# A change to a kernel

A Trainium2 kernel in raw Bass. Each change is traced through the code before it is run; then its result is given, and at the end why.

## The inputs

From the reference program:

~~~python
D_MODEL = 1024
BATCH = 1
SEQ = 256
DEPTH = 2
DEC_BATCH = 8
DEC_SEQ = 8
PAST_LEN = 2048
PAGE_SIZE = 128
GM_WIDTH = 1024
GM_GROUPS = 4
GM_GROUP_DIM = GM_WIDTH // GM_GROUPS
GM_CHUNK = 128
HG_HEADS = 8
HG_DK = 128
HG_DV = 128
HG_WIDTH = HG_HEADS * HG_DK
HG_CHUNK = 64
D_FF = 2816
N_EXPERTS = 8
TOP_K = 2
D_FF_EXPERT = 2816
N_DENSE = (DEPTH + 1) // 2
N_MOE = DEPTH // 2
IN_COLS = 2 * GM_WIDTH + 4 * HG_WIDTH + 2 * D_MODEL
EPS = 1e-6
kernel_name = "hybrid_gmlp_hgrn2_decoder_step"
_drawn_inputs = setup_inputs
def setup_inputs(seed: int = 0) -> dict:
    key = jax.random.key(seed)
    ks = jax.random.split(key, 40)
    nrm = lambda k, shape, s: jax.random.normal(k, shape, jnp.float32) * s
    d = D_MODEL
    return {
        "x_prompt": nrm(ks[0], (BATCH, SEQ, d), 1.0),
        "x_sample": nrm(ks[1], (DEC_BATCH, DEC_SEQ, d), 1.0),
        "c_prompt": nrm(ks[2], (BATCH, d), 1.0),
        "c_sample": nrm(ks[3], (DEC_BATCH, d), 1.0),
        "state_hgrn": nrm(ks[4], (DEPTH, DEC_BATCH, HG_HEADS, HG_DK, HG_DV), 0.5),
        "w_in": nrm(ks[5], (DEPTH, d, IN_COLS), d ** -0.5),
        "gm_ln_w": 1.0 + nrm(ks[6], (DEPTH, GM_WIDTH), 0.02),
        "gm_ln_b": nrm(ks[7], (DEPTH, GM_WIDTH), 0.02),
        "gm_ws": nrm(ks[8], (DEPTH, GM_GROUPS, GM_CHUNK, GM_CHUNK), GM_CHUNK ** -0.5),
        "gm_bs": 1.0 + nrm(ks[9], (DEPTH, GM_GROUPS, GM_CHUNK), 0.02),
        "hg_lb_raw": nrm(ks[10], (DEPTH, HG_WIDTH), 0.5),
        "hg_norm_w": 1.0 + nrm(ks[11], (DEPTH, HG_DV), 0.02),
        "w_branch_a": nrm(ks[12], (DEPTH, GM_WIDTH, d), GM_WIDTH ** -0.5),
        "w_branch_b": nrm(ks[13], (DEPTH, HG_WIDTH, d), HG_WIDTH ** -0.5),
        "w_out": nrm(ks[14], (DEPTH, d, d), d ** -0.5),
        "w_ada": nrm(ks[15], (DEPTH, d, 6 * d), 0.5 * d ** -0.5),
        "b_ada": nrm(ks[16], (DEPTH, 6 * d), 0.02),
        "norm_pre_mix": 1.0 + nrm(ks[17], (DEPTH, d), 0.02),
        "norm_post_mix": 1.0 + nrm(ks[18], (DEPTH, d), 0.02),
        "norm_pre_ffn": 1.0 + nrm(ks[19], (DEPTH, d), 0.02),
        "norm_post_ffn": 1.0 + nrm(ks[20], (DEPTH, d), 0.02),
        "w_ffn_gate": nrm(ks[21], (N_DENSE, d, D_FF), d ** -0.5),
        "w_ffn_up": nrm(ks[22], (N_DENSE, d, D_FF), d ** -0.5),
        "w_ffn_down": nrm(ks[23], (N_DENSE, D_FF, d), D_FF ** -0.5),
        "w_router": nrm(ks[24], (N_MOE, d, N_EXPERTS), d ** -0.5),
        "b_router": nrm(ks[25], (N_MOE, N_EXPERTS), 0.01),
        "w_exp_gate": nrm(ks[26], (N_MOE, N_EXPERTS, d, D_FF_EXPERT), d ** -0.5),
        "w_exp_up": nrm(ks[27], (N_MOE, N_EXPERTS, d, D_FF_EXPERT), d ** -0.5),
        "w_exp_down": nrm(ks[28], (N_MOE, N_EXPERTS, D_FF_EXPERT, d), D_FF_EXPERT ** -0.5),
    }
def setup_inputs(seed=0):
    import zlib
    import numpy as np
    out = dict(_drawn_inputs(seed))
    spreads = {}
    factors = {'gm_ln_w': 7.736,
     'gm_ln_b': 8.885,
     'gm_bs': 10.394,
     'hg_norm_w': 3.793,
     'norm_post_mix': 2.731,
     'norm_post_ffn': 3.095,
     'b_router': 2.852}
    for name, (base, spread) in spreads.items():
        noise = np.random.default_rng([zlib.crc32(name.encode()), seed]).standard_normal(out[name].shape)
        drawn = base * np.exp(spread * noise) if base else spread * noise
        out[name] = __import__('jax').numpy.asarray(drawn.astype(out[name].dtype))
    for name, factor in factors.items():
        out[name] = (out[name] * factor).astype(out[name].dtype)
    return out
~~~

## The kernel

This version passes the check below. Parts that the changes do not touch are left out, as marked.

~~~python
from contextlib import ExitStack
import numpy as np
import concourse.bass as bass
from concourse import mybir
F32 = mybir.dt.float32
F32R = mybir.dt.float32r
I32 = mybir.dt.int32
U8 = mybir.dt.uint8
U32 = mybir.dt.uint32
ALU = mybir.AluOpType
ACT = mybir.ActivationFunctionType
AX = mybir.AxisListType
P = 128
D = 1024
KD = D // P
TP = 256
NS, LS = 8, 8
TS = NS * LS
T = TP + TS
SEQS = 1 + NS
TT = 3
# ... lines 22 to 24 left out
KF = FF // P
NE = 8
DEPTH = 2
EPS = 1e-6
CW = 256
LEVELS = [1, 2, 4, 8, 16, 32, 64]
ADA_TILES = 6 * KD
EXTRA = 4
JOBS = NE + EXTRA
GROUPS = [(0, 512), (1024, 512), (2048, 384)]
GPAIRS = KD * len(GROUPS)
PAIRS = GPAIRS + KF // 2
HI_RING, RAW_RING = 5, 7
TQ = T // 4
AHEAD = 2
# ... lines 40 to 52 left out
SIDE, JAUX = side_units()
assert JAUX % 2 == 0
FILLS = {28: 0, 30: 1}
HM_TILES = (2, 0, 1)
HM_BANKS = ((4, 5, 6), (2, 1, 4))
TABLE_PAIRS = {17: 0, 20: 1, 22: 2, 25: 3, 28: 4}
# ... lines 59 to 64 stand in the diff
TURNED = {tile_at(k)[0]: s for units in SIDE.values() for s, what, k in units if what == "turn"}
PARTS = ["f", "q", "v", "i", "u", "g", "A", "ga", "gb", "B", "O"]
COL = {"u": 0, "v": 1024, "q": 2048, "f": 3072, "i": 4096, "g": 5120, "ga": 6144, "gb": 7168}
RIDES = {("ga", 0): [(0, "o", 0), (9, "norm", 0)],
         ("ga", 1): [(0, "o", 1), (4, "within", 0), (9, "norm", 1)],
         ("ga", 2): [(0, "o", 2), (8, "read", 0), (9, "norm", 2), (11, "back", 0), (13, "step", 0), (15, "step", 1)],
# ... lines 71 to 88 left out
SH1, SC1, G1, SH2, SC2, G2 = range(6)
# ... lines 90 to 93 left out
UW = 4 * CW
RAW_UNITS, HI_UNITS = 9, 5
# ... lines 96 to 152 left out
    def next(self, sem):
        self.n[id(sem)] = self.n.get(id(sem), 0) + 1
        self.eng.wait_ge(sem, self.n[id(sem)])
# ... lines 156 to 159 left out
    def step(self, ins, sem):
        ins.then_inc(sem, 1)
        self.next(sem)
def build(nc, a, out):
    ctx = ExitStack()
    with ctx:
        sems = {}
        def sem(name):
            if name not in sems:
                sems[name] = ctx.enter_context(nc.semaphore(name))
            return sems[name]
        low = (nc.sbuf_base + 31) // 32 * 32
        def at(name, shape, dt, offset):
            return nc.alloc_sbuf_tensor_at(name, shape, dt, offset=low + offset, align_bytes=16)
        RING = 0
        O_X = 73728
        O_H1 = O_X + 10240
# ... lines 177 to 181 left out
        O_I = O_K + 10240
        O_V = O_I + 12288
        O_A = O_V + 12288
# ... lines 185 to 196 left out
        X = at("x", [P, KD, T], F32, O_X)
# ... lines 198 to 222 left out
        PAUSE_O = [[O_I, O_I + 4096, O_I + 8192, O_V, O_F, O_F + 4096, O_F + 8192, O_V + 4096],
                   [O_H1, O_H1 + 4096, O_H1 + HLB, O_H1 + HLB + 4096, O_H2, O_H2 + 4096, O_H2 + HLB, O_H2 + HLB + 4096]]
        PAUSE = [[at(f"pause{s}_{n}", [P, UW], F32, at_) for n, at_ in enumerate(PAUSE_O[s])] for s in range(2)]
        SA = at("sa", [P, KD, T], F32, O_A)
# ... lines 227 to 231 left out
        XTM = at("xtm", [P, TT, D], F32, O_I)
# ... lines 233 to 242 left out
        O_R = RING + 8 * D * RAW_RING
# ... lines 244 to 250 left out
        YEL = at("yel", [P, D], F32R, O_R + 6656)
        YEH = at("yeh", [P, D], F32R, O_R + 10752)
        PTS = at("pts", [P, T], F32R, O_R + 14848)
# ... lines 254 to 259 stand in the diff
        S1 = at("s1", [P, TT, NE], F32, R0 + 320)
        S2 = at("s2", [P, TT, NE], F32, R0 + 416)
        SEL = at("sel", [P, TT, NE], F32, R0 + 512)
        WT = at("wt", [P, TT, NE], F32, R0 + 608)
        PR = at("pr", [P, TT, 4], F32, R0 + 704)
# ... lines 265 to 272 left out
        XI = at("xi", [1, 8], I32, R0 + 1824)
        XF = at("xf", [P, 8], F32, R0 + 1856)
        o = O_M
        CF = at("cf", [P, C_N], F32, o)
        CSF = at("csf", [P, KD, SEQS], F32, o + 7952)
        ROOT1 = at("root1", [P, 1], F32, o + 8288)
        EPST = at("epst", [P, 1], F32, o + 8304)
        MARK = at("mark", [P, 35], F32, o + 18656)
        CM = at("cm", [P, 8, P], U8, o + 2112)
        ONESR = at("ones", [P, P], F32R, o + 3136)
        ONES = ONESR[:, :].bitcast(F32)
# ... lines 284 to 290 left out
        AM = at("am", [P, KD, SEQS], F32, o + 12512)
        LB = at("lb", [P, DEPTH, KD], F32, o + 12800)
        OML = at("oml", [P, DEPTH, KD], F32, o + 12864)
        LT = at("lt", [P, 3, KD], F32, o + 12928)
# ... lines 295 to 305 left out
        PS = ctx.enter_context(nc.psum_tensor("ps", [P, 8, 512], F32))
        ident = CF[:, C_ID:C_ID + P]
        wide = {}
        for l in range(DEPTH):
            for p in PARTS:
                src = {"A": a["w_branch_a"], "B": a["w_branch_b"], "O": a["w_out"]}.get(p, a["w_in"])
                wide[l, p] = (src[l].rearrange("(k p) n -> p k n", p=P), COL.get(p, 0))
        ada_src = [a["w_ada"][l].rearrange("(k p) n -> p k n", p=P) for l in range(DEPTH)]
        gate_src = a["w_ffn_gate"][0].rearrange("(k p) n -> p k n", p=P)
# ... lines 315 to 320 stand in the diff
        ada_made, rows_out, turned = sem("ada_made"), sem("rows_out"), sem("turned")
        aux_in, aux_out = sem("aux_in"), sem("aux_out")
        sq_made, sq_used, ms_made, std_made = sem("sq_made"), sem("sq_used"), sem("ms_made"), sem("std_made")
        dve_step = sem("dve_step")
        x_ready = sem("x_ready")
# ... lines 326 to 328 left out
        gate_out, prod_made, y_made = sem("gate_out"), sem("prod_made"), sem("y_made")
# ... lines 330 to 335 stand in the diff
        def hm_unit(i, h):
# ... lines 337 to 350 left out
        def _(sp):
# ... lines 352 to 355 left out
            def load_unit(n):
                kind, what = UNITS[n]
                if kind == "ada":
                    g, k = what
                    l, part = ADA_GROUPS[g]
                    src = ada_src[l][:, k:k + 1, part * D:(part + 1) * D]
                else:
                    c, part = what
                    if GU_BASE <= c < DOWN_BASE:
                        i, j = (c - GU_BASE) // 2, (c - GU_BASE) % 2
                        src = (gate_src, up_src)[j][:, 4 * part:4 * part + 4, i * CW:(i + 1) * CW]
                    elif DOWN_BASE <= c < DOWN_BASE + 4:
                        k = c - DOWN_BASE
                        src = down_src[:, 4 * part:min(4 * part + 4, KF), k * CW:(k + 1) * CW]
                    else:
                        l = 0 if c < GU_BASE else 1
# ... lines 372 to 382 stand in the diff
                    first = last[s] + RAW_UNITS - 1
                    if n == first and s != 1:
                        sp.wait_ge(sem("on_made"), s // 2 + 1)
# ... lines 386 to 388 left out
            def load_job(job, e, first=False):
# ... lines 390 to 392 left out
                for n in range(PAIRS):
                    if not (first and n < RAW_RING):
                        sp.wait_ge(m_used, job * PAIRS + (n - RAW_RING + 1))
                    for j in range(2):
                        if n < GPAIRS:
                            (c0, w), k = GROUPS[n // KD], n % KD
                            src = (g, u)[j][:, k:k + 1, c0:c0 + 2 * w]
                        else:
                            w, kf = 512, 2 * (n - GPAIRS) + j
                            src = d[:, kf:kf + 1, :]
                        sp.dma_start(MRAW[:, n % RAW_RING, 2 * w * j:2 * w * (j + 1)].unsqueeze(1),
                                     src).then_inc(m_raw[n % RAW_RING], 16)
                    if first and n == RAW_RING - 1:
                        for i, t in enumerate(HM_TILES):
                            rows = P if t < 2 else TS
                            sp.wait_ge(sem("hm0_out"), i + 1)
                            sp.wait_ge(sem("hm1_out"), i + 1)
                            sp.dma_start(HD[1 + P * t:1 + P * t + rows, :], HMF[0:rows, t, :]).then_inc(hd_stored, 16)
            sp.wait_ge(unit_used, len(UNITS))
            sp.wait_ge(psum_out, CHUNKS)
            load_job(0, 0, first=True)
            with sp.Fori(1, NE) as job:
                load_job(job, job)
            sp.wait_ge(sem("routed"), 1)
            extra = sp.value_load(XI[0:1, 4:5], min_val=0, max_val=EXTRA)
            with sp.Fori(0, EXTRA) as k:
# ... lines 419 to 432 stand in the diff
            V = nc.vector
# ... lines 434 to 456 left out
            def pause_turned(s):
                modulation(PAUSE_GROUPS[s])
# ... lines 459 to 466 left out
            def st(ins):
                see.step(ins, dve_step)
# ... lines 469 to 483 left out
            def seq(m):
                return m[:, :, 1:SEQS].unsqueeze(3).broadcast_to([P, m.shape[1], NS, LS])
            def samples(t):
                return t[:, :, TP:T].rearrange("p k (s t) -> p k s t", s=NS)
# ... lines 488 to 533 left out
            def gate_dve(l, w, kind):
                g = mod_tile(l, kind)
                dve.wait_ge(ada_made, made_group(l, kind))
                see.step(V.tensor_tensor(AM[:, :, :], MOD[:, g:g + KD, :],
                                         VEC[:, 1, w + 8 * l:w + 8 * l + 8].unsqueeze(2).broadcast_to([P, KD, SEQS]),
                                         ALU.mult), sem("gate_made"))
            def gated(d):
                return see.note(V.tensor_scalar(SA[:, d, 0:TP], SA[:, d, 0:TP], AM[:, d, 0:1], None, ALU.mult), dve_step)
# ... lines 542 to 549 left out
            def post_norm_dve(c=None):
                rb = rstd_dve(4)
                made = []
                for q in range(5):
                    s, p = slice(2 * q, 2 * q + 2), slice(2 * q - 2, 2 * q)
                    if q == 3 and c is not None:
                        dve.wait_ge(psum_out, c + 1)
                        dve.wait_ge(dve_step, gated_samples(3))
                    if q < 4:
                        made.append(see.note(V.tensor_tensor(SA[:, s, :], SA[:, s, :], over_k(rb, 2),
                                                             ALU.mult), dve_step))
                    if q:
                        dve.wait_ge(dve_step, made[q - 1])
                        V.tensor_tensor(X[:, p, :], X[:, p, :], SA[:, p, :], ALU.add).then_inc(x_ready, 2)
                        see.n[id(x_ready)] = see.n.get(id(x_ready), 0) + 2
# ... lines 565 to 585 left out
                            LT[:, 2:3, :].broadcast_to([P, 2, KD]), ALU.subtract).then_inc(sem("lb_shifted"), 1)
# ... lines 587 to 613 left out
            see.next(sem("lb_exp"))
# ... lines 615 to 945 left out
            def m_lo_part(job, n):
                w = 4 * GROUPS[n % PAIRS // KD][1] if n % PAIRS < GPAIRS else 2 * D
                dve.wait_ge(m_hi, job * PAIRS + (n + 1))
                V.tensor_tensor(MLO[:, n % RAW_RING, 0:w], MRAW[:, n % RAW_RING, 0:w],
                                MHI[:, n % HI_RING, 0:w].bitcast(F32), ALU.subtract).then_inc(m_lo, 1)
# ... lines 951 to 964 left out
                V.tensor_copy(*hm_unit(i, 0)).then_inc(sem("hm0_out"), 1)
# ... lines 966 to 989 left out
            see.next(sem("top_exp"))
# ... lines 991 to 996 left out
            see.next(sem("pos_in"))
# ... lines 998 to 1005 left out
            st(V.memset(WJ[:, :, JOBS:], 0.0))
# ... lines 1007 to 1021 stand in the diff
                else:
                    st(V.tensor_copy(XF[:, 4:5], CNT[:, 5, NE - 1:NE]))
                    V.tensor_copy(XI[0:1, 0:5], XF[0:1, 0:5]).then_inc(sem("routed"), 1)
                    see.next(sem("routed"))
# ... lines 1026 to 1051 left out
            def extra_weights():
                n = [P, EXTRA, TT, NE]
                st(V.tensor_tensor(JT[:, :, :, :], WT[:, :, :].unsqueeze(1).broadcast_to(n),
                                   OH[:, 0].unsqueeze(2).broadcast_to(n), ALU.mult))
                st(V.tensor_reduce(JR[:, :, :], JT[:, :, :, :], AX.X, ALU.add))
                V.tensor_copy(WJ[:, :, NE:NE + EXTRA].rearrange("p t k -> p k t"), JR[:, :, :])
                st(V.tensor_tensor(OH[:, 2], OH[:, 0], CF[:, C_IOTA8:C_IOTA8 + 8].unsqueeze(1).broadcast_to([P, EXTRA, NE]),
# ... lines 1059 to 1064 stand in the diff
                        for i in range(2):
                            dve.wait_ge(gate_out, job * 6 + (2 * (p // KD) + i + 1))
                            if i == 0:
                                dve.wait_ge(m_tile, job * 9 + (3 * (p // KD) + 2))
                            else:
                                dve.wait_ge(m_used, job * PAIRS + (p + 1))
# ... lines 1071 to 1073 left out
                    if p == PAIRS - 1:
                        for h in range(2):
                            dve.wait_ge(y_hi, job * 2 + (h + 1))
                            ins = V.scalar_tensor_tensor(YEL[:, 512 * h:512 * h + 512], PS[:, DOWN_BANKS[h], :], SW[:, 0:1],
# ... lines 1078 to 1085 stand in the diff
                        dve.wait_ge(y_made, job + 1)
                        V.tensor_copy(SW[:, :], IW[:, 0:1])
                    if p - 1 in FILLS:
                        low_fill(FILLS[p - 1], job * 2 + (2 + FILLS[p - 1]))
                    for s, what, k in SIDE[p]:
                        bank = 4 + s % 2
                        if what == "combine":
                            dve.wait_ge(m_aux_in, job * JAUX + (s + 1))
                            V.tensor_tensor(SA[:, k, :], SA[:, k, :], PS[:, bank, 0:T], ALU.add)\
                                .then_inc(m_aux_out, 1)
                        elif what == "turn":
                            f0, nf = tile_at(k)
                            dve.wait_ge(gt_hi, job * 6 + (k + 1))
                            V.tensor_tensor(GTL[:, f0:f0 + nf, :],
                                            PS[:, bank, 0:nf * P].rearrange("p (k n) -> p k n", k=nf),
                                            GTH[:, f0:f0 + nf, :].bitcast(F32), ALU.subtract)\
                                .then_inc(m_aux_out, 1)
# ... lines 1103 to 1105 left out
                        else:
                            dve.wait_ge(m_aux_in, job * JAUX + (s + 1))
                            V.tensor_copy(IW[:, :], PS[:, bank, 0:2]).then_inc(m_aux_out, 1)
                            dve.wait_ge(m_aux_out, job * JAUX + (AHEAD + s + 1))
# ... lines 1110 to 1118 left out
            extra = dve.value_load(XI[0:1, 4:5], min_val=0, max_val=EXTRA)
            with dve.Fori(0, EXTRA) as k:
                with dve.If(k < extra):
                    job_dve(k + NE)
# ... lines 1123 to 1145 stand in the diff
            A = nc.scalar
            made_hi = [0]
            def hi_until(n):
# ... lines 1149 to 1155 stand in the diff
                    made_hi[0] += 1
            def rows_done(at_):
                if at_ in ROWS_AT and ROWS_AT[at_][1] == KD - 2:
                    act.wait_ge(unit_used, ROWS_AT[at_][2] + 2)
                    A.activation(ROWS[:, :], PS[:, 7, 0:CW], ACT.Copy).then_inc(rows_out, 1)
# ... lines 1161 to 1163 left out
            nsq = [0]
            def square(src):
                if nsq[0] >= 4:
                    act.wait_ge(sq_used, nsq[0] - 3)
                A.activation(square_slot(nsq[0]), src, ACT.Square).then_inc(sq_made, 1)
                nsq[0] += 1
            def root_heads():
                act.wait_ge(sq_used, nsq[0])
                A.activation(RST[:, 0:P], PS[:, 6, 0:P], ACT.Sqrt, bias=EPST[:, 0:1], scale=1.0 / P).then_inc(std_made, 1)
            def root_quarters():
                act.wait_ge(sq_used, nsq[0])
                A.activation(RST[:, 0:TQ], PS[:, 6, 0:TQ], ACT.Sqrt, bias=EPST[:, 0:1], scale=1.0 / D).then_inc(std_made, 1)
            def out_chunk(c, k):
# ... lines 1177 to 1184 left out
                else:
                    see.next(sem("gate_made"))
                    root_quarters()
                    for m in range(2):
                        A.activation(SA[:, 2 * k + m, 0:TP], PS[:, 2 * j + m, 0:TP], ACT.Copy,
                                     scale=AM[:, 2 * k + m, 0:1])
# ... lines 1191 to 1202 left out
            def pre_norm_act(l, shift, parts):
                sh = mod_tile(l, shift)
                for d in range(KD):
                    if parts is not None and d % 4 == 0:
                        see.next(sem("hs_made"))
                        A.activation(v3(parts)[:, d:d + 4, TP:T], HT[:, d:d + 4, TP:T], ACT.Copy)\
                            .then_inc(sem("h_hi"), 1)
                    see.next(sem("xr_made"))
# ... lines 1211 to 1213 left out
                    else:
                        A.activation(v3(parts)[:, d, 0:TP], HT[:, d, 0:TP], ACT.Identity, bias=MOD[:, sh + d, 0:1])\
                            .then_inc(sem("h_hi"), 1)
            def v3(t):
# ... lines 1218 to 1239 stand in the diff
                    hi_until(i + 1)
                see.next(sem("hs_made"))
                A.activation(v3(H1H)[:, 2 * i:2 * i + 2, TP:T], HT[:, 2 * i:2 * i + 2, TP:T], ACT.Copy)\
                    .then_inc(sem("h_hi"), 1)
                for d in range(2 * i, 2 * i + 2):
# ... lines 1245 to 1250 stand in the diff
                    pre_norm_act(l, SH1, H1H)
                    pause_rows(1)
                def banks(j):
                    return PS[:, 2 * j:2 * j + 2, 0:T]
                def plain(dst, func, scale=1.0):
                    def one(c, j, n):
                        act.wait_ge(unit_used, ENDS[c])
                        A.activation(dst[:, 2 * n:2 * n + 2, :], banks(j), func, scale=scale).then_inc(psum_out, 1)
                        hi_next(c)
                    return one
                def gates(c, j, n):
                    act.wait_ge(unit_used, ENDS[c])
# ... lines 1263 to 1265 left out
                def mixed_tiles(n):
                    m = LEVELS[n]
                    act.wait_ge(sem("level_made"), 8 * l + n + 1)
                    for t in range(2):
                        src, dst = (x_.rearrange("p h (b two i) -> p h b two i", two=2, i=m)[:, :, :, t]
# ... lines 1271 to 1395 left out
            def m_hi_part(job, n):
                w = 4 * GROUPS[n % PAIRS // KD][1] if n % PAIRS < GPAIRS else 2 * D
                act.wait_ge(m_raw[n % RAW_RING], job * (32 * (PAIRS // RAW_RING)) + 32 * (n // RAW_RING + 1))
                if n >= HI_RING:
                    act.wait_ge(m_used, job * PAIRS + (n - HI_RING + 1))
                A.activation(MHI[:, n % HI_RING, 0:w], MRAW[:, n % RAW_RING, 0:w], ACT.Copy).then_inc(m_hi, 1)
            def gathered(k, number):
                act.wait_ge(xe_in, number + 1)
                A.activation(XEH[:, 4 * k:4 * k + 4, :],
                             PS[:, FILL_BANKS[k], :].rearrange("p (k n) -> p k n", k=4), ACT.Copy).then_inc(xe_hi, 1)
            for i in range(TT):
                act.wait_ge(sem("hm_in"), TT + i + 1)
                A.activation(*hm_unit(i, 1), ACT.Copy).then_inc(sem("hm1_out"), 1)
            pause_rows(2)
            see.next(sem("top_made"))
# ... lines 1411 to 1421 stand in the diff
                        w = GROUPS[p // KD][1]
# ... lines 1423 to 1426 left out
                    if p == PAIRS - 1:
                        act.wait_ge(m_used, job * PAIRS + PAIRS)
# ... lines 1429 to 1436 stand in the diff
                            f0, nf = tile_at(k)
                            act.wait_ge(m_aux_in, job * JAUX + (s + 1))
                            A.activation(GTH[:, f0:f0 + nf, :],
                                         PS[:, 4 + s % 2, 0:nf * P].rearrange("p (k n) -> p k n", k=nf), ACT.Copy)\
# ... lines 1441 to 1446 left out
            extra = act.value_load(XI[0:1, 4:5], min_val=0, max_val=EXTRA)
# ... lines 1448 to 1461 stand in the diff
            small = sem("small_in")
# ... lines 1463 to 1465 left out
            for n, k in enumerate(("norm_pre_mix", "norm_post_mix", "norm_pre_ffn", "norm_post_ffn", "hg_lb_raw")):
# ... lines 1467 to 1469 left out
            pool.memset(ONES[:, :], 1.0).then_inc(sem("ones_set"), 1)
            see.step(pool.memset(MARK[:, :], 0.0), sem("mark_zero"))
            pool.memset(MARK[:, 3:4], 1.0).then_inc(sem("mark_set"), 1)
            pool.memset(EPST[:, :], EPS).then_inc(sem("eps_set"), 1)
# ... lines 1474 to 1526 left out
                pool.dma_start(out["sp"][l, 0].rearrange("h k v -> k h v"), ST[:, 1]).then_inc(sem("sp_stored"), 16)
# ... lines 1528 to 1561 left out
        def _(pe):
# ... lines 1563 to 1570 left out
            def stat(first, last):
# ... lines 1572 to 1577 left out
                for c in range(4):
                    ins = M.matmul(PS[32 * c:32 * c + 32, 6, 0:TQ], ONES[:, 0:32],
                                   square_slot(counts["sq"] - 1)[:, c * TQ:(c + 1) * TQ], start=first, stop=last,
                                   skip_group_check=True)
                ins.then_inc(sq_used, 1)
            def spread_rstd(bank):
                counts["spread"] += 1
                pe.wait_ge(sem("recip_made"), counts["spread"])
                for c in range(4):
                    ins = M.matmul(PS[:, bank, c * TQ:(c + 1) * TQ],
                                   CF[:, C_ID + 32 * c:C_ID + 32 * c + 1].broadcast_to([P, P]), RSTD[:, 0:TQ],
                                   start=True, stop=True, skip_group_check=True)
                ins.then_inc(sem("rstd_spread"), 1)
            def stat_heads(l, n):
# ... lines 1592 to 1596 left out
                pe.wait_ge(sq_made, counts["sq"])
# ... lines 1598 to 1602 left out
            def warm(n, bank):
                for _ in range(n):
                    M.matmul(PS[:, bank, 0:T], ONES[:, :], CF[:, 0:T], start=True, stop=True)
            def stats(tiles=range(KD)):
                for k in tiles:
                    stat(k == 0, k == KD - 1)
            def rows(src, k, bank):
                for c in range(4):
                    ins = M.matmul(PS[32 * c:32 * c + SEQS, bank, 0:CW], CSF[:, k, :], src[:, c * CW:(c + 1) * CW],
# ... lines 1612 to 1618 stand in the diff
                for t in range(2):
                    ins = M.transpose(PS[:, bank, CW + t * P:CW + (t + 1) * P], src[:, t * P:(t + 1) * P], ident)
# ... lines 1621 to 1674 left out
            def tokens(parts, l):
                def one(c, j, n):
# ... lines 1677 to 1680 left out
                    for part in range(2):
# ... lines 1682 to 1689 left out
                        for k in range(4 * part, 4 * part + 4):
                            M.matmul(place(2), both(k), w[0][:, k % 4 * CW:(k % 4 + 1) * CW], start=(k == 0), stop=False,
                                     skip_group_check=True)
                        lo_ready(c, part)
                        for t in range(TT):
                            for k in range(4 * part, 4 * part + 4):
                                x_ = parts[0][:, k * T + t * P:k * T + (t + 1) * P] if t < 2 else both(k)
                                ins = M.matmul(place(t), x_, w[1][:, k % 4 * CW:(k % 4 + 1) * CW],
                                               start=False, stop=(k == KD - 1), skip_group_check=True)
                        ins.then_inc(unit_used, 1)
                    modulation(c, 1)
                return one
# ... lines 1702 to 1717 stand in the diff
                if k < 4:
                    for d in range(4):
                        kd = 4 * (k % 2) + d
                        ins = M.transpose(PS[:, b, d * P:(d + 1) * P], XTM[:, k // 2, kd * P:(kd + 1) * P], ident)
                else:
                    for d in range(KD):
                        ins = M.transpose(PS[:, b, d * TS:(d + 1) * TS], XTM[0:TS, 2, d * P:(d + 1) * P],
                                          CF[0:TS, C_ID:C_ID + TS])
                ins.then_inc(aux_in, 1)
            pe.wait_ge(sem("vec_in"), 16 * 7)
# ... lines 1728 to 1748 stand in the diff
                if l == 0:
                    pe.wait_ge(sem("tail_set"), 2)
# ... lines 1751 to 1760 left out
                def scores(units):
                    for k in range(units):
                        b = aux()
                        for h in range(4 if k < 4 else 8):
                            if k < 4:
                                hh, t0, n = 4 * (k % 2) + h, P * (k // 2), P
                            else:
                                hh, t0, n = h, TP, TS
# ... lines 1769 to 2023 left out
                    pe.wait_ge(sem("hm0_out"), 1)
# ... lines 2025 to 2029 left out
            for e in range(TT):
                ins = M.matmul(PS[:, 1, 8 * e + 8:32].rearrange("p (t e) -> p t e", e=NE), ONES[:, :],
                               SEL[:, e:e + 1, :].broadcast_to([P, TT - e, NE]), start=False, stop=(e == TT - 1),
                               skip_group_check=True)
# ... lines 2034 to 2045 left out
            def combine(d, bank):
                o_, s = PS[:, bank, 0:T], slice(d * P, (d + 1) * P)
                M.matmul(o_, YEH[:, s], PTS[:, :], start=True, stop=False)
# ... lines 2049 to 2060 stand in the diff
                    return MHI[:, p % HI_RING, :], MLO[:, p % RAW_RING, :]
                def lo_ready(p):
                    pe.wait_ge(m_lo, job * PAIRS + (p + 1))
# ... lines 2064 to 2081 left out
                for p in range(PAIRS):
# ... lines 2083 to 2116 left out
                    for s, what, k in SIDE[p]:
                        bank = 4 + s % 2
# ... lines 2119 to 2132 left out
                        ins.then_inc(m_aux_in, 1)
# ... lines 2134 to 2141 left out
            extra = pe.value_load(XI[0:1, 4:5], min_val=0, max_val=EXTRA)
            with pe.Fori(0, EXTRA) as k:
# ... lines 2144 to 2164 stand in the diff
          "b_router", "w_exp_gate", "w_exp_up", "w_exp_down"]
OUTPUTS = {"yp": (1, TP, D), "ys": (NS, LS, D), "sp": (DEPTH, 1, HEADS, P, P), "ss": (DEPTH, NS, HEADS, P, P),
           "v": (DEPTH, NS, LS, D)}
# ... lines 2168 to 2185 left out
~~~

## The check

Each version is built for the chip and then run in the instruction-level simulator with its race detector on. The run must end, and the outputs must be finite and agree with the reference within bounds. A version can fail by a data race, a semaphore race, a deadlock, NaN or inf, wrong values, a read of memory that it has not written, or a refusal by the build. The simulator fills memory that was never written with NaN and refuses most reads of bytes that still belong to an earlier tile.

## Change 1, to the kernel above

~~~diff
--- before.py
+++ after.py
@@ -59,6 +59,10 @@
 GROUP_BANKS = [(0, 1, 2, 3), (6, 7, 2, 3), (0, 1, 6, 7)]
 DOWN_BANKS = (2, 3)
 FILL_BANKS = (6, 7)
+GT_BANKS = ((2, 3), (5, 1))
+Z_BANKS = ((0, 1), (4, 5), (6, 7))
+XT_BANKS = ((2, 3), (0, 1), (4, 5))
+LAST_TILES = [(t, h) for t in range(3) for h in range(2)]
 def tile_at(t):
     c0, w = GROUPS[t // 2]
     return (c0 + w * (t % 2)) // P, w // P
@@ -254,6 +258,11 @@
         SPARE = at("spare", [P, 1], F32, O_R + 2304)
         R0 = O_R + 320
         LG = at("lg", [P, TT, NE], F32, R0)
+        ZS = at("zs", [P, 2, TT], F32, R0)
+        ZT = at("zt", [P, TT], F32, R0 + 32)
+        GT = at("gt", [P, 2, D], F32, O_H1)
+        ZQ = at("zq", [P, 6, 512], F32, RING + 24 * D)
+        GE = at("ge", [P, KD, TS], F32, O_H1 + 8192)
         TOPV = at("topv", [P, TT, 8], F32, R0 + 96)
         TOPI = at("topi", [P, TT, 8], U32, R0 + 192)
         TOPF = at("topf", [P, TT, 2], F32, R0 + 288)
@@ -315,6 +324,7 @@
         up_src = a["w_ffn_up"][0].rearrange("(k p) n -> p k n", p=P)
         down_src = a["w_ffn_down"][0].rearrange("(k p) n -> p k n", p=P)
         raw_in = [sem(f"raw_in{n}") for n in range(RAW_UNITS)]
+        first_in = [sem(f"first_in{n}") for n in range(KD)]
         hi_made, lo_made = sem("hi_made"), sem("lo_made")
         unit_used = sem("unit_used")
         psum_out = sem("psum_out")
@@ -330,6 +340,8 @@
         m_aux_in, m_aux_out, p_made, gt_hi = sem("m_aux_in"), sem("m_aux_out"), sem("p_made"), sem("gt_hi")
         m_tile, xe_in, xe_out, y_hi = sem("m_tile"), sem("xe_in"), sem("xe_out"), sem("y_hi")
         xe_hi, idx_made, xg_in, hd_stored = sem("xe_hi"), sem("idx_made"), sem("xg_in"), sem("hd_stored")
+        def raw_count(u):
+            return 16 * (u // RAW_UNITS + (u % RAW_UNITS >= KD))
         def chunks(base, n, body):
             for k in range(n):
                 body(base + k, k % 2, k)
@@ -372,11 +384,17 @@
                         p, k = PARTS[(c - 70 * l) // 4], c % 70 % 4 if l == 0 else (c - 70) % 4
                         w, c0 = wide[l, p]
                         src = w[:, 4 * part:4 * part + 4, c0 + k * CW:c0 + (k + 1) * CW]
-                if n >= RAW_UNITS:
+                if n < KD:
+                    sp.dma_start(PAUSE[1][n][:, :].unsqueeze(1), src).then_inc(first_in[n], 16)
+                    return
+                if n >= KD + RAW_UNITS:
                     sp.wait_ge(unit_used, n - RAW_UNITS + 1)
                 sp.dma_start(RAW[:, n % RAW_UNITS, 0:unit_columns(n)].rearrange("p (k n) -> p k n", k=src.shape[1]),
                              src).then_inc(raw_in[n % RAW_UNITS], 16)
             last = (ENDS[BASE[0, "gb"] + 3], ENDS[DOWN_BASE - 1], ENDS[BASE[1, "gb"] + 3])
+            xtm = sem("xtm_in")
+            sp.dma_start(XTM[:, 0:2, :], a["x_prompt"][0].rearrange("(t p) d -> p t d", p=P)).then_inc(xtm, 16)
+            sp.dma_start(XTM[0:TS, 2, :], a["x_sample"].rearrange("s t d -> (s t) d")).then_inc(xtm, 16)
             for n in range(len(UNITS)):
                 load_unit(n)
                 for s in range(3):
@@ -419,14 +437,16 @@
                 with sp.If(k < extra):
                     e = sp.value_load(XI[0:1, bass.ds(k, 1)], min_val=0, max_val=NE - 1)
                     load_job(k + NE, e)
-            for n in range(HI_RING):
+            for n in range(HI_RING - 2):
                 sp.wait_ge(m_used, extra * PAIRS + (NE * PAIRS + n - RAW_RING + 1))
                 for j in range(2):
                     sp.dma_start(MRAW[:, n, D * j:D * (j + 1)], wg[0, 0:P, 0:D]).then_inc(m_raw[n], 16)
+            for t in range(2):
+                sp.wait_ge(sem("y_out"), 2 * t + 2)
+                sp.dma_start(out["yp"][0, P * t:P * t + P, :], XTM[:, t, :]).then_inc(sem("y_stored"), 16)
             sp.wait_ge(sem("y_out"), 2 * TT)
-            sp.dma_start(out["yp"][0].rearrange("(t p) d -> p t d", p=P), XTM[:, 0:2, :]).then_inc(sem("y_stored"), 16)
             sp.dma_start(out["ys"].rearrange("s t d -> (s t) d"), XTM[0:TS, 2, :]).then_inc(sem("y_stored"), 16)
-            sp.wait_ge(sem("y_stored"), 32)
+            sp.wait_ge(sem("y_stored"), 48)
         @block.vector
         def _(dve):
             see = Seen(dve)
@@ -1007,15 +1027,16 @@
             choose(0)
             dve.wait_ge(sem("pick_in"), 1)
             picked(PS[:, 0, 0:2])
+            pause_turned(2)
+            gate_dve(1, 48, G2)
+            dve.wait_ge(hd_stored, 16 * TT)
+            V.tensor_copy(GE[:, :, :].rearrange("p k (s t) -> p k s t", s=NS), seq(AM)).then_inc(sem("ge_made"), 1)
             m_lo_part(0, 0)
             m_lo_part(0, 1)
-            pause_turned(2)
             for k in range(2):
                 low_fill(k, k)
             dve.wait_ge(m_aux_out, 2)
             V.memset(SW[:, :], 0.0).then_inc(y_made, 1)
-            m_lo_part(0, 2)
-            m_lo_part(0, 3)
             def tables(part):
                 if part < 4:
                     (first_table, owners, extra_slots, extra_weights)[part]()
@@ -1059,6 +1080,8 @@
                                    ALU.mult))
                 st(V.tensor_reduce(XF[:, 0:EXTRA], OH[:, 2], AX.X, ALU.add))
             def job_dve(job, first=False):
+                m_lo_part(job, 2)
+                m_lo_part(job, 3)
                 for p in range(PAIRS):
                     if p < GPAIRS and p % KD == KD - 1:
                         w = GROUPS[p // KD][1]
@@ -1078,8 +1101,7 @@
                                                          YEH[:, 512 * h:512 * h + 512].bitcast(F32),
                                                          ALU.mult, ALU.subtract)
                         ins.then_inc(y_made, 1)
-                        m_lo_part(job, p + HI_RING - 2)
-                    if p != PAIRS - 2:
+                    if p < PAIRS - 2:
                         m_lo_part(job, p + HI_RING - 1)
                     if p == 0:
                         dve.wait_ge(sem("iw_made"), 1)
@@ -1123,23 +1145,23 @@
             dve.wait_ge(m_aux_out, extra * JAUX + (NE * JAUX + AHEAD))
             dve.wait_ge(xe_out, extra * 2 + (NE * 2 + 2))
             V.tensor_copy(SPARE[:, 0:1], SW[:, :]).then_inc(idx_made, EXTRA)
-            gate_dve(1, 48, G2)
-            sq0 = nsq[0]
-            for d in range(KD):
-                dve.wait_ge(m_aux_in, extra * JAUX + (NE * JAUX + d + 1))
-                V.tensor_tensor(SA[:, d, :], SA[:, d, :], PS[:, 4 + d % 2, 0:T], ALU.add).then_inc(m_aux_out, 1)
-                if d >= 2:
-                    dve.wait_ge(sq_made, sq0 + d - 1)
-                    gated(d - 2)
-            for d in range(KD - 2, KD):
-                dve.wait_ge(sq_made, sq0 + d + 1)
-                gated(d)
-            st(V.tensor_tensor(samples(SA), samples(SA), seq(AM), ALU.mult))
-            post_norm_dve()
-            for t in range(TT):
-                dve.wait_ge(sem("y_in"), TT + t + 1)
+            see.step(V.memset(ZS[:, :, :], 0.0), sem("zs_zero"))
+            dve.wait_ge(sem("gt_out"), 4)
+            for i, (t, h) in enumerate(LAST_TILES):
+                n, g = (P, 0) if t < 2 else (TS, 1)
+                dve.wait_ge(sem("z_squared"), i + 1)
+                V.tensor_tensor(XTM[0:n, t, 512 * h:512 * h + 512], PS[0:n, Z_BANKS[t][h], :],
+                                GT[0:n, g, 512 * h:512 * h + 512], ALU.mult).then_inc(sem("z_gated"), 1)
+            see.step(V.tensor_tensor(ZT[:, :], ZS[:, 0, :], ZS[:, 1, :], ALU.add), sem("z_summed"))
+            see.next(sem("z_root"))
+            st(V.reciprocal(ZT[:, :], ZT[:, :]))
+            dve.wait_ge(sem("z_gated"), len(LAST_TILES))
+            for t, h in LAST_TILES:
                 n = P if t < 2 else TS
-                V.tensor_copy(XTM[0:n, t, 512:1024], PS[0:n, 4 + t, :]).then_inc(sem("y_out"), 1)
+                see.next(sem("xt_in"))
+                V.scalar_tensor_tensor(XTM[0:n, t, 512 * h:512 * h + 512], XTM[0:n, t, 512 * h:512 * h + 512],
+                                       ZT[0:n, t:t + 1], PS[0:n, XT_BANKS[t][h], :], ALU.mult, ALU.add)\
+                    .then_inc(sem("y_out"), 1)
         @block.scalar
         def _(act):
             see = Seen(act)
@@ -1149,7 +1171,7 @@
                 while made_hi[0] < min(n, len(SPLIT)):
                     h, u = made_hi[0], SPLIT[made_hi[0]]
                     w = unit_columns(u)
-                    act.wait_ge(raw_in[u % RAW_UNITS], 16 * (u // RAW_UNITS + 1))
+                    act.wait_ge(raw_in[u % RAW_UNITS], raw_count(u))
                     if h >= HI_UNITS:
                         act.wait_ge(unit_used, SPLIT[h - HI_UNITS] + 1)
                     A.activation(WHI[:, h % HI_UNITS, 0:w], RAW[:, u % RAW_UNITS, 0:w], ACT.Copy).then_inc(hi_made, 1)
@@ -1218,22 +1240,19 @@
                 return t[:, 0:KD * T].rearrange("p (k t) -> p k t", k=KD)
             act.dma_start(CT[0:1, :], a["c_prompt"]).then_inc(sem("c_in"), 16)
             act.dma_start(CT[1:SEQS, :], a["c_sample"]).then_inc(sem("c_in"), 16)
-            xtm = sem("xtm_in")
-            act.dma_start(XTM[:, 0:2, :], a["x_prompt"][0].rearrange("(t p) d -> p t d", p=P)).then_inc(xtm, 16)
-            act.dma_start(XTM[0:TS, 2, :], a["x_sample"].rearrange("s t d -> (s t) d")).then_inc(xtm, 16)
             act.wait_ge(sem("c_in"), 32)
             A.activation(CT[:, :], CT[:, :], ACT.Silu).then_inc(sem("c_made"), 1)
             def rows_copy(g):
                 act.wait_ge(unit_used, KD * (g + 1))
                 A.activation(ROWS0[:, g, :], PS[:, 2 + g, 0:CW], ACT.Copy).then_inc(rows_out, 1)
+            act.wait_ge(sem("ones_set"), 1)
+            A.activation(ROOT1[:, :], ONES[:, 0:1], ACT.Sqrt)
             act.wait_ge(aux_out, 6)
             for d in range(KD):
                 square(X[:, d, :])
             act.wait_ge(sem("eps_set"), 1)
             root_quarters()
             rows_copy(0)
-            see.next(sem("lb_shifted"))
-            A.activation(LT[:, 0:2, :], LT[:, 0:2, :], ACT.Exp).then_inc(sem("lb_exp"), 1)
             rows_copy(1)
             for i in range(4):
                 if i < 2:
@@ -1245,6 +1264,8 @@
                     see.next(sem("xr_made"))
                     A.activation(v3(H1H)[:, d, 0:TP], HT[:, d, 0:TP], ACT.Identity,
                                  bias=MOD[:, mod_tile(0, SH1) + d, 0:1]).then_inc(sem("h_hi"), 1)
+            see.next(sem("lb_shifted"))
+            A.activation(LT[:, 0:2, :], LT[:, 0:2, :], ACT.Exp).then_inc(sem("lb_exp"), 1)
             hi_until(HI_UNITS)
             for l in range(DEPTH):
                 if l:
@@ -1411,11 +1432,18 @@
             A.activation(PR[:, :, 0:1], PR[:, :, 0:1], ACT.Exp).then_inc(sem("top_exp"), 1)
             for n in range(3):
                 m_hi_part(0, n)
+            act.wait_ge(hd_stored, 16 * TT)
+            act.wait_ge(sem("gt_in"), 1)
+            for g in range(2):
+                for h in range(2):
+                    n = (P, TS)[g]
+                    A.activation(GT[0:n, g, 512 * h:512 * h + 512], PS[0:n, GT_BANKS[g][h], :], ACT.Copy)\
+                        .then_inc(sem("gt_out"), 1)
             for k in range(2):
                 gathered(k, k)
-            for n in range(3, HI_RING):
-                m_hi_part(0, n)
             def job_act(job):
+                m_hi_part(job, 3)
+                m_hi_part(job, 4)
                 A.activation(SPARE[:, 0:1], ONES[:, 0:1], ACT.Silu)
                 for p in range(PAIRS):
                     if p < GPAIRS and p % KD == KD - 1:
@@ -1429,8 +1457,7 @@
                         for h in range(2):
                             A.activation(YEH[:, 512 * h:512 * h + 512], PS[:, DOWN_BANKS[h], :], ACT.Copy,
                                          scale=SW[:, 0:1]).then_inc(y_hi, 1)
-                        m_hi_part(job, p + HI_RING - 1)
-                    if p != PAIRS - 2:
+                    if p < PAIRS - 2:
                         m_hi_part(job, p + HI_RING)
                     for s, what, k in SIDE[p]:
                         if what == "turn":
@@ -1448,14 +1475,15 @@
             with act.Fori(0, EXTRA) as k:
                 with act.If(k < extra):
                     job_act(k + NE)
-            for d in range(KD):
-                act.wait_ge(m_aux_out, extra * JAUX + (NE * JAUX + AHEAD + d + 1))
-                square(SA[:, d, :])
-            root_quarters()
-            for t in range(TT):
+            A.activation(ROOT1[:, :], ONES[:, 0:1], ACT.Sqrt)
+            see.next(sem("zs_zero"))
+            for i, (t, h) in enumerate(LAST_TILES):
                 n = P if t < 2 else TS
-                act.wait_ge(sem("y_in"), t + 1)
-                A.activation(XTM[0:n, t, 0:512], PS[0:n, (0, 1, 3)[t], :], ACT.Copy).then_inc(sem("y_out"), 1)
+                act.wait_ge(sem("z_in"), i + 1)
+                A.activation(ZQ[0:n, i, :], PS[0:n, Z_BANKS[t][h], :], ACT.Square, accum_out=ZS[0:n, h, t:t + 1])\
+                    .then_inc(sem("z_squared"), 1)
+            see.next(sem("z_summed"))
+            A.activation(ZT[:, :], ZT[:, :], ACT.Sqrt, bias=EPST[:, 0:1], scale=1.0 / D).then_inc(sem("z_root"), 1)
         @block.gpsimd
         def _(pool):
             see = Seen(pool)
@@ -1612,7 +1640,11 @@
                                    start=(k == 0), stop=(k == KD - 1), skip_group_check=True)
                 return ins
             def rows_unit(u, k, bank):
-                pe.wait_ge(raw_in[u % RAW_UNITS], 16 * (u // RAW_UNITS + 1))
+                if u < KD:
+                    pe.wait_ge(first_in[u], 16)
+                    rows(PAUSE[1][u], k, bank).then_inc(unit_used, 1)
+                    return
+                pe.wait_ge(raw_in[u % RAW_UNITS], raw_count(u))
                 rows(RAW[:, u % RAW_UNITS, :], k, bank).then_inc(unit_used, 1)
             def turn(g, src, bank):
                 pe.wait_ge(rows_out, g + 1)
@@ -1702,16 +1734,12 @@
             H1, H2 = (H1H, H1L), (H2H, H2L)
             pe.wait_ge(sem("small_in"), 16)
             pe.wait_ge(sem("ones_set"), 1)
-            for bank in (2, 3, 7):
-                warm(1, bank)
             pe.wait_ge(sem("c_made"), 1)
             b = aux()
             for d in range(KD):
                 ins = M.transpose(PS[:, b, d * 16:d * 16 + SEQS], CT[:, d * P:(d + 1) * P], CF[0:SEQS, C_ID:C_ID + SEQS])
             ins.then_inc(aux_in, 1)
             pe.wait_ge(aux_out, 1)
-            rows_unit(0, 0, 2)
-            rows_unit(1, 1, 2)
             pe.wait_ge(sem("xtm_in"), 32)
             for k in range(5):
                 b = aux()
@@ -1728,21 +1756,21 @@
             b = aux()
             M.transpose(PS[:, b, 0:96], VR[0:96, 0, :], CF[0:96, C_ID:C_ID + 96])
             M.transpose(PS[:, b, P:P + 82], VR[0:82, 1, :], CF[0:82, C_ID:C_ID + 82]).then_inc(aux_in, 1)
-            for k in range(2, 5):
+            for k in range(2):
                 rows_unit(k, k, 2)
             for k in range(KD):
                 stat(k == 0, k == KD - 1)
+            rows_unit(2, 2, 2)
+            rows_unit(3, 3, 2)
             spread_rstd(4)
-            for k in range(5, KD):
+            for k in range(4, KD):
                 rows_unit(k, k, 2)
             rows_unit(KD, 0, 3)
             turn(0, ROWS0[:, 0, :], 2)
             for k in range(1, KD):
                 rows_unit(KD + k, k, 3)
-                if k >= 3:
-                    warm(1, 0)
             turn(1, ROWS0[:, 1, :], 3)
-            warm(4, 0)
+            warm(3, 0)
             n_operand = 0
             read_at = {}
             for l in range(DEPTH):
@@ -2049,12 +2077,22 @@
                 return M.matmul(o_, YEL[:, s], PTS[:, :], start=False, stop=True)
             pe.wait_ge(p_made, 1)
             pick(PS[:, 0, 0:2]).then_inc(sem("pick_in"), 1)
-            warm(8, 3)
+            pe.wait_ge(sem("gate_made"), 4)
+            pe.wait_ge(sem("ge_made"), 1)
+            pe.wait_ge(sem("hm0_out"), TT)
+            for g in range(2):
+                for d in range(KD):
+                    gate = GE[:, d, :] if g else AM[:, d, 0:1].broadcast_to([P, P])
+                    ins = M.matmul(PS[0:(P, TS)[g], GT_BANKS[g][d // 4], d % 4 * P:(d % 4 + 1) * P], gate, ident,
+                                   start=True, stop=True, skip_group_check=True)
+            ins.then_inc(sem("gt_in"), 1)
+            warm(3, 4)
             pe.wait_ge(xg_in, 16)
             for k in range(2):
                 if k:
                     pe.wait_ge(ada_made, len(ADA_GROUPS))
                 fill(k)
+            pe.wait_ge(sem("gt_out"), 4)
             def job_pe(job):
                 pe.wait_ge(xe_out, job * 2 + 2)
                 def pair(p):
@@ -2144,21 +2182,26 @@
                 with pe.If(k < extra):
                     job_pe(k + NE)
             pe.wait_ge(xe_out, extra * 2 + (NE * 2 + 2))
-            warm(4, 7)
+            pe.wait_ge(m_aux_out, extra * JAUX + (NE * JAUX + AHEAD))
+            for t, h in LAST_TILES:
+                n, t0 = (P if t < 2 else TS), P * t
+                for d in range(4):
+                    M.matmul(PS[0:n, Z_BANKS[t][h], d * P:(d + 1) * P], SA[:, 4 * h + d, t0:t0 + n], ident,
+                             start=(d == 0), stop=False, skip_group_check=True)
             pe.wait_ge(y_made, extra + (NE + 1))
-            for d in range(KD):
-                pe.wait_ge(m_aux_out, extra * JAUX + (NE * JAUX + AHEAD + d - 1))
-                combine(d, 4 + d % 2).then_inc(m_aux_in, 1)
-            stats()
-            spread_rstd(4)
-            warm(13, 7)
-            for h in range(2):
-                pe.wait_ge(x_ready, 3 * KD + 4 * h + 4)
-                for t in range(TT):
-                    b, n, t0 = (4 + t if h else (0, 1, 3)[t]), (P if t < 2 else TS), P * t
-                    for d in range(4):
-                        ins = M.transpose(PS[0:n, b, d * P:(d + 1) * P], X[:, 4 * h + d, t0:t0 + n], ident)
-                    ins.then_inc(sem("y_in"), 1)
+            for t, h in LAST_TILES:
+                n, t0, s = (P if t < 2 else TS), P * t, slice(512 * h, 512 * h + 512)
+                M.matmul(PS[0:n, Z_BANKS[t][h], :], PTS[:, t0:t0 + n], YEH[:, s], start=False, stop=False,
+                         skip_group_check=True)
+                M.matmul(PS[0:n, Z_BANKS[t][h], :], PTS[:, t0:t0 + n], YEL[:, s], start=False, stop=True,
+                         skip_group_check=True).then_inc(sem("z_in"), 1)
+            for i, (t, h) in enumerate(LAST_TILES):
+                n, t0 = (P if t < 2 else TS), P * t
+                if t:
+                    pe.wait_ge(sem("z_gated"), i - 1)
+                for d in range(4):
+                    ins = M.transpose(PS[0:n, XT_BANKS[t][h], d * P:(d + 1) * P], X[:, 4 * h + d, t0:t0 + n], ident)
+                ins.then_inc(sem("xt_in"), 1)
 INPUTS = ["x_prompt", "x_sample", "c_prompt", "c_sample", "state_hgrn", "w_in", "gm_ln_w", "gm_ln_b", "gm_ws", "gm_bs",
           "hg_lb_raw", "hg_norm_w", "w_branch_a", "w_branch_b", "w_out", "w_ada", "b_ada", "norm_pre_mix",
           "norm_post_mix", "norm_pre_ffn", "norm_post_ffn", "w_ffn_gate", "w_ffn_up", "w_ffn_down", "w_router",
~~~

### Trace

1. Hunks in order.
- Constants: `GT_BANKS`, `Z_BANKS`, `XT_BANKS`, `LAST_TILES`.
- Buffers: `ZS`, `ZT` on the `LG` bytes, `GT` and `GE` at `O_H1`, `ZQ` at `RING + 24 * D`.
- Sync: units 0..7 go to `PAUSE[1]` under `first_in`, the rest to `RAW`. The XTM loads move from scalar to sync. The drain shrinks from 5 pairs to 3. yp is stored in two DMAs, `y_stored` to 48.
- Vector: `pause_turned(2)` and `gate_dve(1, 48, G2)` come earlier, and the `GE` copy is new; `m_lo_part` 2 and 3 move into the job; the tail is new.
- Scalar: `raw_count`, ROOT1 Sqrt, LT Exp later, GT copies, `m_hi_part` 3 and 4 in the job, new tail.
- PE: `rows_unit` has a first branch. `for bank in (2, 3, 7): warm(1, bank)` is removed. Rows units are reordered, gate matmuls are added, and the tail is token-major.

2. Do the `raw_in` counts match? Slot 8 is first filled by u=8: 16*(0+1)=16. Slot 0 is first filled by u=9: 16*(1+0)=16. u=17 is the second fill of slot 8: 16*(1+1)=32. u=18 gives 32, the second fill of slot 0. Each matches its number of loads. For reuse, n=17 waits `unit_used` >= 9, which is unit 8 consumed. n=9..16 fill slots never used before, so no wait is needed.

3. `PAUSE[1]` lies over H1 and H2. Could scalar write H1H while a first unit is read? The H1H write uses MOD, which comes from `turn(1, ...)`. That follows `rows_copy(0)` with `act.wait_ge(unit_used, KD * (g + 1))` = 8, so all eight reads are over. Whether HT or the square slots share these bytes is in lines left out.

4. XTM loads: the same semaphore and two increments of 16, and PE waits 32. Sync issues them before any unit and waits for nothing there. This one is clean.

5. Rows in bank 2. `rows` writes `PS[32 * c:32 * c + SEQS, bank, 0:CW]`, with SEQS = 9. Over c=0..3 the written partitions are 0..8, 32..40, 64..72 and 96..104. Partitions 9..31, 41..63, 73..95 and 105..127 are not written by it. Scalar then runs `A.activation(ROWS0[:, g, :], PS[:, 2 + g, 0:CW], ACT.Copy)` over all 128 partitions and 256 columns. For g=0 it reads bank 2, for g=1 bank 3. Later `A.activation(ROWS[:, :], PS[:, 7, 0:CW], ...)` reads bank 7 in the same way.

6. Who wrote the other 92 partitions before? The removed loop did: `warm(1, bank)` writes `PS[:, bank, 0:T]`, all 128 partitions and 320 columns, for exactly banks 2, 3 and 7. That covers the 256 columns read. Its data was finite, from ONES and CF.

7. Does a remaining write cover them before `rows_copy(0)`? On PE the printed order is now the c transposes in `aux()` banks, five XTM transposes in `aux()` banks, the VR transposes in an `aux()` bank, rows 0 and 1 in bank 2, stats in bank 6, rows 2 and 3, `spread_rstd(4)`, rows 4..7, unit 8 in bank 3, then `turn(0, ..., 2)`. The turn writes columns from CW on and waits for `rows_out`, so it comes after the copy. The `aux()` body is left out. It is also called by `scores` while chunks use `PS[:, 2 * j:2 * j + 2, 0:T]`, j in 0,1, so banks 0..3 belong to the chunks, and bank 6 is used by stats. No printed write reaches the gaps in bank 2. `warm(3, 0)` goes to bank 0. The `warm` calls formerly inside the second rows loop also used bank 0.

8. Does the gap matter? The copy reads never-written PSUM, which the simulator holds as NaN. The NaNs go to ROWS0, and `turn` transposes `src[:, ...]` over all 128 partitions against `ident`. On TensorE a transpose takes the data and identity as operands, so NaN rows enter that too. The bad read occurs at the first copy, on every schedule.

9. LT Exp now follows the `xr_made` loop. Could vector wait for `lb_exp` before making `hs_made`? Vector's `see.next(sem("lb_exp"))` stands 27 lines after `lb_shifted`, and the lines between are left out. This stays undecided.

10. Job rings. Low parts: start 0,1; job 2,3; then p+4 for p=0..32, that is 4..36, ending with parts 0,1 of the next job. High parts: start 0,1,2; job 3,4; then p+5 gives 5..37, so 0,1,2 of the next. PAIRS=35. High slot 3 was last used by part 33, and scalar has waited for `m_used` of PAIRS at p=34. The drain needs parts 0..2, and sync loads 3. These agree.

11. `ZQ` occupies 24576..36863, that is MRAW slots 3 and 4 (8192 bytes each). The drain fills only slots 0..2, and the last job's slot data has been consumed before the tail. The shortened drain closes that.

12. Gate rows: `GT` is [P,2,D] fp32, 8192 bytes, and `GE` begins at +8192. Vector and scalar both wait `hd_stored` 48 before overwriting H1, so the HMF stores are finished. The Copy to `GT` waits `gt_in`, and PE waits `gt_out` 4 before jobs use banks 2 and 3. `GT` group 1 writes 64 partitions and is read on 64.

13. Tail: `Z_BANKS` are six distinct banks, 0,1,4,5,6,7. `start=(d == 0)` clears the bank's bits once, and d=1..3 overwrite disjoint columns. The PTS matmuls then add. For i=2 (t=1) the transposes enter bank 0 after `z_gated` >= 1, for i=3 bank 1 after 2, and for i=4,5 banks 4,5 after 3 and 4. These match the gated tiles. `ZS` is zeroed first, so the `ZT` rows 64..127 for t=2 are finite. `y_out` reaches 2, 4, 6 for the three stores.

14. Ranking: the uncovered PSUM read in step 5 is met at the kernel's start and does not depend on timing. The `lb_exp` order is only possible. The forecast is a read of never-written PSUM at `rows_copy(0)`, with NaN as its possible visible form. The reservation is an initialising write in lines left out.

Verdict before the run: it reads memory that it has not written, or goes out of bounds (chance of passing: 32 in 100).

### Result

The version read memory that it had not written, or went out of bounds.

~~~text
RuntimeError: Attempt to read data for psum tensor ps (id: 1) accessed memory that's partially uninitialized
~~~

## Trying a fix

Steps 5 to 7 found this fault. The partially uninitialized read of psum tensor `ps` is likely the `ROWS0` copy at `PS[:, 2 + g, 0:CW]`, since the removed loop alone covered the gaps. Banks 2, 3 and 7 all need that write back before their first row matmul.

~~~diff
--- before.py
+++ after.py
@@ -1735,4 +1735,6 @@
             pe.wait_ge(sem("small_in"), 16)
             pe.wait_ge(sem("ones_set"), 1)
+            for bank in (2, 3, 7):
+                warm(1, bank)
             pe.wait_ge(sem("c_made"), 1)
             b = aux()
~~~

Each `warm(1, bank)` writes 128 partitions and 320 columns, more than the 256 columns copied, after the waits for `small_in` and `ones_set`. It runs ahead of every row matmul on the same queue and changes no semaphore count. The remaining risk is a second fault hidden so far: the `lb_exp` order, or `PAUSE[1]` bytes shared with a buffer in left-out lines. Neither has printed evidence against it, so a pass is more likely. Chance of passing: 86 in 100.

The patched version passed the check.

The passing run confirms that the restored writes remove the refused read; it was not run on a chip. The message names no bank and the run tested the three banks together, so which copy was refused, and the need for each bank, rest on the code, and "alone covered the gaps" rests partly on the left-out `aux()`. The patch cures the fault, because the gap bytes are now really written. It gives up one part of the change, the removal of those three matmuls; the rest stays.

## Why change 1 failed

The deciding rule is the checker's, shown by the message: a copy's read that is partly uninitialized is refused, even where its producer wrote the rest. Before the change, the three full-height `warm` calls protected the copies.

The chip does not refuse such a read. The Trainium skill's PSUM page says a kernel starts with what the previous one left, 0.0 in a fresh process. Finite leftovers likely fall in unused transposed columns. A leftover NaN or inf entering `turn` might spread through the identity product; the readers of the turned rows are left out and this is not run, so harm is unclear.

The trace in hindsight. The forecast was right and its cause is the real one; steps 5 to 7 decided it. Recounted, two details are off, and neither bears on the forecast. In step 9 the `lb_exp` wait stands 28 lines after `lb_shifted`, with 27 left-out lines between them. Step 8 lets NaNs go on into `ROWS0` and `turn`, but the message shows that the simulator refuses the read itself. Step 7 rested on the left-out `aux()` body, which the result bears out. Step 9's doubt about `lb_exp` rested on left-out lines. The patched version keeps that order and passes, so it does not deadlock there. The same pass finds no fault in step 3's overlap of HT or the square slots with `PAUSE[1]`, nor in the ring, gate and tail places of steps 10 to 13.

To carry over. When a change removes filler matmuls such as `warm`, list the partitions and columns they wrote in each bank. Compare them with every later read of that bank that reaches partitions or columns which its real producer does not write.
